# Scalar engine converts streamed weight tiles three ahead, instead of one, across all weight phases

A Trainium2 kernel in raw Bass, reviewed for correctness before it was run.

## The reference

~~~python
import jax, jax.numpy as jnp
from jax import lax
import numpy as np
D_MODEL = 2048
BATCH = 1
SEQ = 256
DEPTH = 1
CHUNK = 64
HEAD_DIM = 128
N_HEADS_A = 8
N_HEADS_B = 8
WIDTH_A = N_HEADS_A * HEAD_DIM
WIDTH_B = N_HEADS_B * HEAD_DIM
MIX_WIDTH = WIDTH_A + WIDTH_B
LEFT_CHUNKS = 8
BAND = (LEFT_CHUNKS + 1) * CHUNK
MAX_REL = 128
IDX_HEADS = 16
IDX_DIM = 64
TOPK_MAX = 256
Q_BLOCK = 128
ROPE_THETA = 500000.0
ROPE_FRACTION = 4
PEER_HEADS = 8
PEER_KEYS = 128
PEER_EXPERTS = PEER_KEYS * PEER_KEYS
PEER_QDIM = 256
PEER_TOPK = 16
PEER_BLOCK = 128
PLE_DIM = 256
IN_PROJ_WIDTH = 3 * WIDTH_A + 3 * WIDTH_B + IDX_HEADS * IDX_DIM + IDX_DIM + IDX_HEADS
EPS = 1e-6
kernel_name = "hybrid_chunk_relpos_dsa_peer_block"
def rms_norm(x, g):
    xf = x.astype(jnp.float32)
    y = xf * lax.rsqrt(jnp.mean(xf * xf, axis=-1, keepdims=True) + EPS)
    return (y * g.astype(jnp.float32)).astype(x.dtype)
def partial_rope(x, pos):
    rot = x.shape[-1] // ROPE_FRACTION
    half = rot // 2
    inv_freq = 1.0 / (ROPE_THETA ** (jnp.arange(half, dtype=jnp.float32) / half))
    ang = pos.astype(jnp.float32)[..., None] * inv_freq
    cos = jnp.cos(ang)[:, :, None, :]
    sin = jnp.sin(ang)[:, :, None, :]
    x1 = x[..., :half].astype(jnp.float32)
    x2 = x[..., half:rot].astype(jnp.float32)
    r1 = (x1 * cos - x2 * sin).astype(x.dtype)
    r2 = (x2 * cos + x1 * sin).astype(x.dtype)
    return jnp.concatenate([r1, r2, x[..., rot:]], axis=-1)
def split_offsets():
    sizes = (WIDTH_A, WIDTH_A, WIDTH_A, WIDTH_B, WIDTH_B, WIDTH_B,
             IDX_HEADS * IDX_DIM, IDX_DIM, IDX_HEADS)
    offs = []
    acc = 0
    for s in sizes[:-1]:
        acc += s
        offs.append(acc)
    return offs
def chunked_relpos_attention(q, k, v, rel_bias):
    B, S, H, d = q.shape
    nc = S // CHUNK
    qc = q.reshape(B, nc, CHUNK, H, d)
    pad = ((0, 0), (LEFT_CHUNKS * CHUNK, 0), (0, 0), (0, 0))
    kp = jnp.pad(k, pad).reshape(B, nc + LEFT_CHUNKS, CHUNK, H, d)
    vp = jnp.pad(v, pad).reshape(B, nc + LEFT_CHUNKS, CHUNK, H, d)
    band_idx = jnp.arange(nc)[:, None] + jnp.arange(LEFT_CHUNKS + 1)[None, :]
    kb = kp[:, band_idx].reshape(B, nc, BAND, H, d)
    vb = vp[:, band_idx].reshape(B, nc, BAND, H, d)
    s = jnp.einsum('bcqhd,bckhd->bhcqk', qc, kb, preferred_element_type=jnp.float32) * (d ** -0.5)
    dist = jnp.arange(CHUNK)[:, None] + LEFT_CHUNKS * CHUNK - jnp.arange(BAND)[None, :]
    dist = jnp.clip(dist, -MAX_REL, MAX_REL) + MAX_REL
    bias = rel_bias[:, dist].astype(jnp.float32)
    key_chunk = jnp.arange(nc)[:, None] - LEFT_CHUNKS + jnp.arange(LEFT_CHUNKS + 1)[None, :]
    valid = jnp.repeat(key_chunk >= 0, CHUNK, axis=1)
    s = s + bias[None, :, None]
    s = jnp.where(valid[None, None, :, None, :], s, -jnp.inf)
    pr = jax.nn.softmax(s, axis=-1)
    o = jnp.einsum('bhcqk,bckhd->bcqhd', pr.astype(vb.dtype), vb)
    return o.reshape(B, S, H * d)
def dsa_attention(q, k, v, q_idx, k_idx, w_idx):
    B, S, H, d = q.shape
    topk = min(TOPK_MAX, S // 4)
    nb = S // Q_BLOCK
    key_chunk = jnp.arange(S) // CHUNK
    def to_blocks(a):
        return a.reshape((B, nb, Q_BLOCK) + a.shape[2:]).swapaxes(0, 1)
    def block_fn(args):
        qb, qib, wb, start = args
        q_chunk = (start + jnp.arange(Q_BLOCK)) // CHUNK
        logits = jnp.einsum('bqhi,bsi->bqhs', qib, k_idx,
                            preferred_element_type=jnp.float32) * (IDX_DIM ** -0.5)
        score = jnp.einsum('bqh,bqhs->bqs', wb.astype(jnp.float32) * (IDX_HEADS ** -0.5),
                           jax.nn.relu(logits))
        admissible = key_chunk[None, :] <= q_chunk[:, None]
        score = jnp.where(admissible[None], score, -jnp.inf)
        _, sel = lax.top_k(score, topk)
        sel_ok = key_chunk[sel] <= q_chunk[None, :, None]
        ks = jax.vmap(lambda kk, ii: kk[ii])(k, sel)
        vs = jax.vmap(lambda vv, ii: vv[ii])(v, sel)
        att = jnp.einsum('bqhd,bqkhd->bqhk', qb, ks, preferred_element_type=jnp.float32) * (d ** -0.5)
        att = jnp.where(sel_ok[:, :, None, :], att, -jnp.inf)
        pr = jax.nn.softmax(att, axis=-1)
        return jnp.einsum('bqhk,bqkhd->bqhd', pr.astype(vs.dtype), vs)
    starts = jnp.arange(nb, dtype=jnp.int32) * Q_BLOCK
    out = lax.map(block_fn, (to_blocks(q), to_blocks(q_idx), to_blocks(w_idx), starts))
    return out.swapaxes(0, 1).reshape(B, S, H * d)
def peer_ffn(x, w_query, sub_keys, expert_u, expert_v):
    B, S, D = x.shape
    nb = S // PEER_BLOCK
    half = PEER_QDIM // 2
    xb = x.reshape(B, nb, PEER_BLOCK, D).swapaxes(0, 1)
    def block_fn(xt):
        qv = (xt @ w_query).reshape(B, PEER_BLOCK, PEER_HEADS, 2, half)
        s1 = jnp.einsum('bthd,nd->bthn', qv[..., 0, :], sub_keys[0], preferred_element_type=jnp.float32)
        s2 = jnp.einsum('bthd,nd->bthn', qv[..., 1, :], sub_keys[1], preferred_element_type=jnp.float32)
        v1, i1 = lax.top_k(s1, PEER_TOPK)
        v2, i2 = lax.top_k(s2, PEER_TOPK)
        cand = (v1[..., :, None] + v2[..., None, :]).reshape(B, PEER_BLOCK, PEER_HEADS, PEER_TOPK * PEER_TOPK)
        sc, ci = lax.top_k(cand, PEER_TOPK)
        e1 = jnp.take_along_axis(i1, ci // PEER_TOPK, axis=-1)
        e2 = jnp.take_along_axis(i2, ci % PEER_TOPK, axis=-1)
        expert = e1 * PEER_KEYS + e2
        g = jax.nn.softmax(sc, axis=-1)
        u_sel = expert_u[expert]
        v_sel = expert_v[expert]
        act = jax.nn.gelu(jnp.einsum('btd,bthkd->bthk', xt, u_sel, preferred_element_type=jnp.float32))
        coef = (g * act).astype(xt.dtype)
        return jnp.einsum('bthk,bthkd->btd', coef, v_sel)
    out = lax.map(block_fn, xb)
    return out.swapaxes(0, 1).reshape(B, S, D)
def setup_inputs(seed: int = 0) -> dict:
    key = jax.random.key(seed)
    ks = jax.random.split(key, 20)
    f32 = jnp.float32
    def nrm(k, shape, scale):
        return jax.random.normal(k, shape, f32) * scale
    def gain(k, shape):
        return 1.0 + 0.01 * jax.random.normal(k, shape, f32)
    x = jax.random.normal(ks[0], (BATCH, SEQ, D_MODEL), f32)
    p = jax.random.normal(ks[1], (DEPTH, BATCH, SEQ, PLE_DIM), f32)
    offset = jax.random.randint(ks[2], (BATCH, 1), 0, 1024, dtype=jnp.int32)
    positions = offset + jnp.arange(SEQ, dtype=jnp.int32)[None, :]
    return {
        "x": x,
        "p": p,
        "positions": positions,
        "norm_mix": gain(ks[3], (DEPTH, D_MODEL)),
        "w_in": nrm(ks[4], (DEPTH, D_MODEL, IN_PROJ_WIDTH), D_MODEL ** -0.5),
        "qk_norm_a": gain(ks[5], (DEPTH, 2, HEAD_DIM)),
        "qk_norm_b": gain(ks[6], (DEPTH, 2, HEAD_DIM)),
        "rel_bias": nrm(ks[7], (DEPTH, N_HEADS_A, 2 * MAX_REL + 1), 0.1),
        "w_out": nrm(ks[8], (DEPTH, MIX_WIDTH, D_MODEL), MIX_WIDTH ** -0.5),
        "norm_ffn": gain(ks[9], (DEPTH, D_MODEL)),
        "peer_query": nrm(ks[10], (DEPTH, D_MODEL, PEER_HEADS * PEER_QDIM), D_MODEL ** -0.5),
        "peer_sub_keys": nrm(ks[11], (DEPTH, 2, PEER_KEYS, PEER_QDIM // 2), (PEER_QDIM // 2) ** -0.5),
        "peer_u": nrm(ks[12], (DEPTH, PEER_EXPERTS, D_MODEL), D_MODEL ** -0.5),
        "peer_v": nrm(ks[13], (DEPTH, PEER_EXPERTS, D_MODEL), PEER_HEADS ** -0.5),
        "norm_ple": gain(ks[14], (DEPTH, D_MODEL)),
        "ple_gate": nrm(ks[15], (DEPTH, D_MODEL, D_MODEL), D_MODEL ** -0.5),
        "ple_proj": nrm(ks[16], (DEPTH, PLE_DIM, D_MODEL), PLE_DIM ** -0.5),
    }
def reference(x, p, positions, norm_mix, w_in, qk_norm_a, qk_norm_b, rel_bias, w_out,
              norm_ffn, peer_query, peer_sub_keys, peer_u, peer_v, norm_ple, ple_gate, ple_proj):
    B, S, _ = x.shape
    offs = split_offsets()
    h = x
    for i in range(DEPTH):
        hn = rms_norm(h, norm_mix[i])
        proj = hn @ w_in[i]
        qa, ka, va, qb, kb, vb, qi, ki, wi = jnp.split(proj, offs, axis=-1)
        qa = rms_norm(qa.reshape(B, S, N_HEADS_A, HEAD_DIM), qk_norm_a[i, 0])
        ka = rms_norm(ka.reshape(B, S, N_HEADS_A, HEAD_DIM), qk_norm_a[i, 1])
        va = va.reshape(B, S, N_HEADS_A, HEAD_DIM)
        out_a = chunked_relpos_attention(qa, ka, va, rel_bias[i])
        qb = partial_rope(rms_norm(qb.reshape(B, S, N_HEADS_B, HEAD_DIM), qk_norm_b[i, 0]), positions)
        kb = partial_rope(rms_norm(kb.reshape(B, S, N_HEADS_B, HEAD_DIM), qk_norm_b[i, 1]), positions)
        vb = vb.reshape(B, S, N_HEADS_B, HEAD_DIM)
        qi = partial_rope(qi.reshape(B, S, IDX_HEADS, IDX_DIM), positions)
        ki = partial_rope(ki[:, :, None, :], positions)[:, :, 0, :]
        out_b = dsa_attention(qb, kb, vb, qi, ki, wi)
        h = h + jnp.concatenate([out_a, out_b], axis=-1) @ w_out[i]
        h = h + peer_ffn(rms_norm(h, norm_ffn[i]), peer_query[i], peer_sub_keys[i], peer_u[i], peer_v[i])
        gate = jax.nn.sigmoid(rms_norm(h, norm_ple[i]) @ ple_gate[i])
        h = h + gate * (p[i] @ ple_proj[i])
    return h
_drawn_inputs = setup_inputs
def setup_inputs(seed=0):
    import zlib
    import numpy as np
    out = dict(_drawn_inputs(seed))
    spreads = {}
    factors = {'qk_norm_a': 8.0,
     'qk_norm_b': 7.147,
     'rel_bias': 3.004,
     'norm_ffn': 3.433,
     'norm_ple': 8.0}
    for name, (base, spread) in spreads.items():
        noise = np.random.default_rng([zlib.crc32(name.encode()), seed]).standard_normal(out[name].shape)
        drawn = base * np.exp(spread * noise) if base else spread * noise
        out[name] = __import__('jax').numpy.asarray(drawn.astype(out[name].dtype))
    for name, factor in factors.items():
        out[name] = (out[name] * factor).astype(out[name].dtype)
    return out
~~~

## The kernel before

This version passed the check below.

Parts that the change does not touch are left out, as marked.

~~~python
from contextlib import ExitStack
import numpy as np
import concourse.bass as bass
from concourse import mybir
F32 = mybir.dt.float32
F32R = mybir.dt.float32r
U32 = mybir.dt.uint32
I32 = mybir.dt.int32
ALU = mybir.AluOpType
ACT = mybir.ActivationFunctionType
AX = mybir.AxisListType
P = 128
T = 256
TT = T // P
D = 2048
KC = D // P
HD = 128
HALF = 1024
ROUND = 8
RAW, HI, LO = 4, 4, 2
NH = 16
IH, IDIM = 16, 64
CH = 64
TOPK = 64
PH, PN, PK = 8, 128, 16
NE1 = 128
EPS = 1e-6
THETA = 500000.0
SCALE = float(HD) ** -0.5
NEG = -1.0e30
TAKEN = -3.0e38
SMALL = 144
N_SMALL, N_PLAIN, N_QK = 8, 48, 64
N_OUT, N_QUERY, N_U, N_V, N_PROJ, N_GATE = 32, 32, 256, 256, 8, 32
B_SMALL = 0
B_PLAIN = B_SMALL + N_SMALL
B_QK = B_PLAIN + N_PLAIN
B_OUT = B_QK + N_QK
B_QUERY = B_OUT + N_OUT
B_U = B_QUERY + N_QUERY
B_V = B_U + N_U
B_PROJ = B_V + N_V
B_GATE = B_PROJ + N_PROJ
N_ALL = B_GATE + N_GATE
TAIL_ORDER = [0, 1, 2, 3] + list(range(6, 16)) + [4, 5]
class Tally:
    def __init__(self, eng, sem):
        self.eng, self.sem = eng, sem
        self.total, self.i, self.per, self.k = 0, None, 0, 0
    def enter(self, i, per):
        self.i, self.per, self.k = i, per, 0
    def leave(self, n):
        assert self.k == self.per, (self.k, self.per)
        self.total += n * self.per
        self.i = None
    def mark(self, ins):
        ins.then_inc(self.sem, 1)
        if self.i is None:
            self.total += 1
            return self.total
        self.k += 1
        return self.i * self.per + (self.total + self.k)
    def now(self):
        return self.total if self.i is None else self.i * self.per + (self.total + self.k)
    def seq(self, ins):
        self.eng.wait_ge(self.sem, self.mark(ins))
def layer_kernel(nc, xT, pT, pos, norms, head_gains, bias_a, subkeys,
                 w_small, w_plain, w_qk, w_out, w_query, w_u, w_v, w_proj, w_gate, out):
    ctx = ExitStack()
    with ctx:
        def sb(name, shape, dt=F32):
            return ctx.enter_context(nc.sbuf_tensor(name, shape, dt))
        def sem(name):
            return ctx.enter_context(nc.semaphore(name))
        big = sb("big", [P, NE1 * T])
        X1 = sb("x_hi", [P, KC, T], F32R)
        X2 = sb("x_lo", [P, KC, T], F32R)
        WR = sb("w_raw", [P, RAW, HALF])
        WL = sb("w_lo", [P, LO, HALF], F32R)
        OHA = WR[:, 2, :].rearrange("p (s n) -> p s n", n=P)
        OHB = WR[:, 3, :].rearrange("p (s n) -> p s n", n=P)
        IOTA = sb("iota_row", [P, P])
        WH = sb("w_hi", [P, HI, HALF], F32R)
        IDENT = sb("ident", [P, P])
        ONES = sb("ones", [P, P])
        RSTDB = sb("rstd_bcast", [P, T])
        TMP = sb("tmp", [P, 2, T])
        E1T = sb("e1_t", [P, T])
        E2T = sb("e2_t", [P, T])
        GT = sb("g_t", [P, T])
        GAIN = sb("gain", [P, 3, KC])
        MISC = sb("misc", [P, 24])
        RSTD1 = MISC[:, 0:2]
        SSC = MISC[:, 2:4]
        VAR = MISC[:, 4:6]
        RSC = MISC[:, 6:8]
        MHALF = MISC[:, 8:24]
        def view(off, *shape, dt=None):
            n = int(np.prod(shape))
            v = big[:, off:off + n]
            if dt is not None:
                v = v.bitcast(dt)
            if len(shape) == 2:
                v = v.rearrange("p (a b) -> p a b", b=shape[1])
            elif len(shape) == 3:
                v = v.rearrange("p (a b c) -> p a b c", b=shape[1], c=shape[2])
            return v
        XT = view(24576, KC, T)
        SQ0 = view(28672, 4, HALF)
        O_QI, O_VB, O_VA, O_QK, O_KI = 0, 2048, 4096, 6144, 14336
        QI = view(O_QI, TT, IH, IDIM)
        V_ = {8: view(O_VB, TT, HALF), 0: view(O_VA, TT, HALF)}
        KI = view(O_KI, TT, SMALL)
        POSI = view(14624, TT, dt=I32)
        POSF = view(14626, TT)
        ANG = view(14628, TT, 16)
        ANGK = view(14660, TT, 16)
        ANGA = view(14692, TT, 16)
        COS = view(14724, TT, 16)
        SIN = view(14756, TT, 16)
        COS8 = view(14788, TT, 8)
        SIN8 = view(14804, TT, 8)
        HG = view(15104, 4, HD)
        SS = view(15616, 4, TT, 8)
        RS = view(15680, 4, TT * 8)
        O_ROPE = 24576
        BIAS = view(15872, 8, 384)
        MASKB = view(18944, 384)
        SCORE = view(19328, 384)
        QIT = view(19712, 2, T)
        KIT = view(20224, T)
        RELU = view(20480, 2, 384)
        QKT = view(21248, 2, 512)
        S_ = view(22272, 2, 384)
        PR_ = view(23040, 2, 384)
        PT_ = view(23808, 2, 384)
        SMX = ctx.enter_context(nc.sbuf_tensor("softmax_small", [P, 2, 4], F32))
        T8 = ctx.enter_context(nc.sbuf_tensor("top8", [P, 8], F32))
        HT = view(0, KC, T)
        SQ = view(4096, T)
        SQACC = view(4352, T)
        QT = view(16384, 4, T)
        SALL = view(17408, TT, 2 * PH, PN)
        SUBK = view(21504, 2, PN)
        SC = view(21760, 2, PN)
# ... lines 146 to 149 left out
        IJU = view(22368, 2, PK, dt=U32)
        IJF = view(22400, 2, PK)
        C16 = view(22432, PK)
        CIU = view(22448, PK, dt=U32)
        CAND = view(22528, PK, PK)
        CAND2 = view(22784, PK * PK)
        OH = view(23040, PK, PK)
        TOK = view(23552, 3, TT * PH * PK)
        IOTA16 = view(24320, PK)
        GSUM = view(24336, TT * PH)
        SQ4 = view(10240, KC, T)
        PROJ = view(4608, KC, T)
        PTIN = view(9728, 2, T)
        ps = [ctx.enter_context(nc.psum_tensor(f"bank{b}", [P, 512], F32)) for b in range(8)]
        h_scratch = nc.dram_tensor("h_scratch", (P, KC, T), F32, kind="Internal").ap()
# ... lines 165 to 220 left out
        def _(sp):
            def load(slot, src, width):
                sp.dma_start(WR[:, slot % RAW, 0:width], src).then_inc(raw_ready[slot % RAW], 16)
            def stream(base, w, n, first=0):
                def tile(i, s):
                    sp.wait_ge(lo_ready, i * ROUND + (base + s + 1 - RAW))
                    load(s, w[bass.ds(i * ROUND + s, 1), :, :].rearrange("a p n -> p (a n)"), HALF)
                for s in range(first, ROUND if first else 0):
                    tile(0, s)
                with sp.Fori(1 if first else 0, n // ROUND) as i:
                    for s in range(ROUND):
                        tile(i, s)
# ... lines 233 to 244 left out
            sp.dma_start(BIAS, bias_a).then_inc(bias_loaded, 16)
            stream(B_PLAIN, w_plain, N_PLAIN)
            stream(B_QK, w_qk, N_QK)
            for s in range(RAW):
                sp.wait_ge(lo_ready, B_OUT + s + 1 - RAW)
# ... lines 250 to 272 left out
            for s in range(ROUND):
                sp.wait_ge(lo_ready, B_PROJ + s + 1 - RAW)
                load(s, w_proj[s], 512)
            stream(B_GATE, w_gate, N_GATE)
# ... lines 277 to 281 left out
        def _(pool):
# ... lines 283 to 285 left out
            nc.gpsimd.affine_select(out=IDENT[:, :], in_=IDENT[:, :], compare_op=ALU.not_equal, fill=1.0, base=0,
                                    pattern=[[-1, P]], channel_multiplier=1).then_inc(consts, 1)
            nc.gpsimd.iota(IOTA[:, :], pattern=[[1, P]], base=0, channel_multiplier=0,
                           allow_small_or_imprecise_dtypes=True).then_inc(iota_ready, 1)
            own.seq(nc.gpsimd.memset(MHALF, -0.5))
            def inv_rms(which):
                pool.wait_ge(ssc_ready, which)
                own.seq(nc.gpsimd.tensor_scalar(VAR, SSC, 1.0 / D, EPS, ALU.mult, ALU.add))
                nc.gpsimd.tensor_tensor(RSTD1 if which == 1 else RSC, VAR, MHALF[:, 0:2], ALU.pow).then_inc(rstd_ready, 1)
            inv_rms(1)
            def rope(t, heads, half, cos, sin, last_inc):
                x1, x2 = t[:, :, :, 0:half], t[:, :, :, half:2 * half]
                def tmp(j):
                    return view(O_ROPE + 256 * j, TT, heads, half)
                def bc(c):
                    return c.unsqueeze(2).broadcast_to([P, TT, heads, half])
                a, b, c, d = (tmp(j) for j in range(4))
                nc.gpsimd.tensor_tensor(a, x1, bc(cos), ALU.mult)
                nc.gpsimd.tensor_tensor(b, x2, bc(sin), ALU.mult)
                nc.gpsimd.tensor_tensor(c, x2, bc(cos), ALU.mult)
                own.seq(nc.gpsimd.tensor_tensor(d, x1, bc(sin), ALU.mult))
                own.mark(nc.gpsimd.tensor_tensor(x1, a, b, ALU.subtract))
                own.seq(nc.gpsimd.tensor_tensor(x2, c, d, ALU.add))
                if last_inc is not None:
                    pool.nop().then_inc(last_inc, 1)
            pool.wait_ge(x2_ready, KC)
            pool.wait_ge(sqsum_ready, 1)
            pool.wait_ge(trig_ready, 3)
            pool.wait_ge(xblk_evac, 1)
            rope(KI[:, :, 0:2 * IDIM].rearrange("p t (h d) -> p t h d", d=IDIM), 2, 8, COS8, SIN8, None)
            pool.wait_ge(xblk_evac, 3)
            rope(QI, IH, 8, COS8, SIN8, qi_roped)
            pool.wait_ge(hg_loaded, 16)
            for g in range(4):
                pool.wait_ge(xblk_evac, 7 + 2 * (g + 1))
                own.seq(nc.gpsimd.tensor_scalar(RS[:, g, :], SS[:, g, :, :].rearrange("p a b -> p (a b)"),
                                                1.0 / HD, EPS, ALU.mult, ALU.add))
                own.seq(nc.gpsimd.tensor_tensor(RS[:, g, :], RS[:, g, :], MHALF, ALU.pow))
                q3 = big[:, O_QK + 2048 * g:O_QK + 2048 * (g + 1)].rearrange("p (h d) -> p h d", d=HD)
                own.seq(nc.gpsimd.tensor_tensor(q3, q3, RS[:, g, :].unsqueeze(2).broadcast_to([P, TT * 8, HD]), ALU.mult))
                ins = nc.gpsimd.tensor_tensor(q3, q3, HG[:, g, :].unsqueeze(1).broadcast_to([P, TT * 8, HD]), ALU.mult)
                if g < 2:
                    own.seq(ins)
                    rope(big[:, O_QK + 2048 * g:O_QK + 2048 * (g + 1)].rearrange("p (t h d) -> p t h d", t=TT, d=HD),
                         8, 16, COS, SIN, qk_normed)
                else:
                    ins.then_inc(qk_normed, 1)
            pool.wait_ge(o_mm, NH)
            own.seq(nc.gpsimd.memset(SQACC, 0.0))
            with pool.Fori(0, KC) as i:
                own.enter(i, 2)
                pool.wait_ge(h_ready, i + 1)
                h = at(i)
                own.seq(nc.gpsimd.tensor_tensor(SQ, h, h, ALU.mult))
                own.seq(nc.gpsimd.tensor_tensor(SQACC, SQACC, SQ, ALU.add))
                own.leave(KC)
            pool.nop().then_inc(sq_done, 1)
            inv_rms(2)
            inv_rms(3)
        @block.scalar
        def _(act):
            own = Tally(act, act_own)
            def hi(s, n, width):
                act.wait_ge(raw_ready[s % RAW], wave(n, s % RAW))
                if not (isinstance(n, int) and n < HI):
                    act.wait_ge(pe_done, n + (1 - HI))
                nc.scalar.activation(WH[:, s % HI, 0:width], WR[:, s % RAW, 0:width], ACT.Copy).then_inc(hi_ready, 1)
            def wave(n, s):
                return 16 * (n // RAW + 1) if isinstance(n, int) else (n - s) * (16 // RAW) + 16
            act.wait_ge(norms_loaded, 16)
            for j in range(8):
                for k in (2 * j, 2 * j + 1):
                    if k % 4 == 0:
                        act.wait_ge(x_loaded[k // 4], 16)
                    nc.scalar.activation(X1[:, k, :], XT[:, k, :], ACT.Copy, scale=GAIN[:, 0, k:k + 1]).then_inc(x1_ready, 1)
                hi(j, j, 2 * SMALL)
            hi(0, B_PLAIN, HALF)
            for q in range(4):
                nc.scalar.activation(SQ0[:, q, :], XT[:, 4 * q:4 * q + 4, :].rearrange("p a b -> p (a b)"),
                                     ACT.Square).then_inc(sq_ready, 1)
            act.wait_ge(angles_ready, 1)
            own.mark(nc.scalar.activation(SIN, ANG, ACT.Sin))
            own.mark(nc.scalar.activation(COS, ANGA, ACT.Sin))
            act.wait_ge(act_own, own.total)
            nc.scalar.activation(COS8, COS[:, :, 0:16:2], ACT.Copy).then_inc(trig_ready, 1)
            nc.scalar.activation(SIN8, SIN[:, :, 0:16:2], ACT.Copy).then_inc(trig_ready, 1)
            act.nop().then_inc(trig_ready, 1)
            act.wait_ge(rstd_ready, 1)
            act.wait_ge(pe_done, B_PLAIN)
            for tt in range(TT):
                ins = nc.scalar.activation(KI[:, tt, :], ps[2 + tt][:, 0:SMALL], ACT.Copy, scale=RSTD1[:, tt:tt + 1])
            ins.then_inc(xblk_evac, 1)
            def evac_block(n_end, bank, dst, squares=None):
                act.wait_ge(pe_done, n_end)
                if squares is not None:
                    act.wait_ge(act_own, own.now())
                for tt in range(TT):
                    if squares is not None:
                        for hh in range(4):
                            own.mark(nc.scalar.activation(SQJ[:, 4 * tt + hh, :], ps[bank + tt][:, hh * HD:(hh + 1) * HD], ACT.Square,
                                                 scale=RSTD1[:, tt:tt + 1], accum_out=squares(tt, hh)))
                    ins = nc.scalar.activation(dst(tt), ps[bank + tt][:, :], ACT.Copy, scale=RSTD1[:, tt:tt + 1])
                ins.then_inc(xblk_evac, 1)
            SQJ = view(28672, 8, HD)
            with act.Fori(0, 3) as i:
                for u in range(1, 17):
                    hi(u % ROUND, i * 16 + (B_PLAIN + u), HALF)
                    if u % 8 == 0:
                        b = u // 8 - 1
                        evac_block(i * 16 + (B_PLAIN + u), 2 * b,
                                   lambda tt: big[:, bass.ds(i * 2048 + (tt * 1024 + b * 512), 512)])
            with act.Fori(0, 4) as i:
                own.enter(i, 16)
                for u in range(1, 17):
                    hi(u % ROUND, i * 16 + (B_QK + u), HALF)
                    if u % 8 == 0:
                        b = u // 8 - 1
                        evac_block(i * 16 + (B_QK + u), 2 * b,
                                   lambda tt: big[:, bass.ds(i * 2048 + (O_QK + tt * 1024 + b * 512), 512)],
                                   lambda tt, hh: big[:, bass.ds(i * 16 + (15616 + tt * 8 + b * 4 + hh), 1)])
                own.leave(4)
            act.wait_ge(it_mm, 1)
            nc.scalar.activation(KIT, ps[4][:, 0:T], ACT.Copy).then_inc(it_ready, 1)
            def qi_evac(pr):
                act.wait_ge(it_mm, pr + 2)
                if pr >= 2:
                    act.wait_ge(lg_mm, 2 * (pr - 1))
                nc.scalar.activation(QIT[:, pr % 2, :], ps[5 - pr % 2][:, 0:T], ACT.Copy).then_inc(it_ready, 1)
            qi_evac(0)
            for pr in range(IH // 2):
                if pr + 1 < IH // 2:
                    qi_evac(pr + 1)
                for h in (2 * pr, 2 * pr + 1):
                    act.wait_ge(lg_mm, h + 1)
                    if h >= 2:
                        act.wait_ge(acc_done, h - 1)
                    nc.scalar.activation(RELU[:, h % 2, :], ps[6 + h % 2][:, 0:384], ACT.Relu,
                                         scale=float(IDIM) ** -0.5 * float(IH) ** -0.5).then_inc(relu_ready, 1)
            def qkt(j):
                act.wait_ge(qk_tr, j + 1)
                if j >= 2:
                    act.wait_ge(s_mm, j - 1)
                nc.scalar.activation(QKT[:, j % 2, :], ps[4 * (j % 2)][:, :], ACT.Copy).then_inc(qkt_ready, 1)
            qkt(0)
            qkt(1)
            for j in range(NH):
                s = j % 2
                act.wait_ge(s_ready, j + 1)
                if j >= 2:
                    act.wait_ge(pt_tr, j - 1)
                nc.scalar.activation(PR_[:, s, 0:128], S_[:, s, 0:128], ACT.Exp, bias=SMX[:, s, 0:1],
                                     accum_out=SMX[:, s, 2:3]).then_inc(exp_ready, 1)
                nc.scalar.activation(PR_[:, s, 128:384], S_[:, s, 128:384], ACT.Exp, bias=SMX[:, s, 1:2],
                                     accum_out=SMX[:, s, 3:4]).then_inc(exp_ready, 1)
                if j + 2 < NH:
                    qkt(j + 2)
                act.wait_ge(pt_tr, j + 1)
                nc.scalar.activation(PT_[:, s, :], ps[4 * s + 2][:, 0:384], ACT.Copy).then_inc(pt_ready, 1)
                act.wait_ge(o_mm, j + 1)
                nc.scalar.activation(X1[:, j, :], ps[4 * s + 3][:, 0:T], ACT.Copy).then_inc(o1_ready, 1)
            with act.Fori(0, N_OUT // ROUND) as i:
                for u in range(1, ROUND + 1):
                    hi(u % ROUND, i * ROUND + (B_OUT + u), HALF)
            act.wait_ge(pe_done, B_QUERY)
            for k in range(KC):
                act.wait_ge(h_ready, k + 1)
                nc.scalar.activation(X1[:, k, :], HT[:, k, :], ACT.Copy, scale=GAIN[:, 1, k:k + 1]).then_inc(x1_ready, 1)
            def s_evac(i, m):
                act.wait_ge(sk_mm, i * 4 + (m + 1))
                nc.scalar.activation(
                    SALL[:, :, bass.ds(i * 4 + m, 1), :].rearrange("p t a n -> p t (a n)"),
                    ps[4 + m][:, 0:T].rearrange("p (t n) -> p t n", t=TT), ACT.Copy).then_inc(sall_ready, 1)
            for u in range(1, ROUND + 1):
                hi(u % ROUND, B_QUERY + u, HALF)
                if u == 5:
                    act.wait_ge(bc_mm, 1)
                    nc.scalar.activation(RSTDB[:, :], ps[7][:, 0:T], ACT.Copy).then_inc(rstdb_ready, 1)
            for m in range(4):
                s_evac(0, m)
            with act.Fori(1, N_QUERY // ROUND) as i:
                for u in range(1, ROUND + 1):
                    hi(u % ROUND, i * ROUND + (B_QUERY + u), HALF)
                for m in range(4):
                    s_evac(i, m)
            def gelu_units(i):
                for u in range(1, ROUND + 1):
                    hi(u % ROUND, i * ROUND + (B_U + u), HALF)
                    if u % 2 == 0:
                        m = u // 2 - 1
                        act.wait_ge(tmp_ready, i * 4 + (4 + m + 1))
                        nc.scalar.activation(at(i * 4 + m), TMP[:, m % 2, :],
                                             ACT.Gelu_apprx_tanh).then_inc(act_ready, 1)
            act.wait_ge(h_stored, 16)
            act.nop().then_inc(act_ready, 2)
            with act.Fori(0, 16) as i:
                gelu_units(i)
            act.wait_ge(graw_ready, 1)
            nc.scalar.activation(TOK[:, 2, :], TOK[:, 2, :], ACT.Exp).then_inc(gexp_ready, 1)
            for w in range(3):
                act.wait_ge(tok_mm, w + 1)
                nc.scalar.activation((E1T, E2T, GT)[w][:, :], ps[4 + w][:, 0:T], ACT.Copy).then_inc(tokt_ready, 1)
            with act.Fori(16, 32) as i:
                gelu_units(i)
            def c1(i, slot):
                nc.scalar.activation(X1[:, slot, :], at(i), ACT.Copy).then_inc(c1_ready, 1)
            act.wait_ge(g_done, 64)
            c1(0, 0)
            with act.Fori(0, N_V // ROUND - 1) as i:
                for u in range(1, ROUND + 1):
                    if u % 2 == 0:
                        c1(i * 4 + u // 2, (u // 2) % 4)
                    hi(u % ROUND, i * ROUND + (B_V + u), HALF)
            for u in range(1, ROUND + 1):
                if u % 2 == 0 and u < ROUND:
                    c1(NE1 - 4 + u // 2, u // 2)
                hi(u % ROUND, B_V + N_V - ROUND + u, HALF if u < ROUND else 512)
            act.wait_ge(p_loaded, 16)
            nc.scalar.activation(X1[:, 4:6, :], PTIN, ACT.Copy).then_inc(p1_ready, 1)
            for u in range(1, ROUND + 1):
                hi(u % ROUND, B_PROJ + u, 512 if u < ROUND else HALF)
                act.wait_ge(pe_done, B_PROJ + u)
                for m in (2 * u - 2, 2 * u - 1):
                    nc.scalar.activation(PROJ[:, m, :], ps[m % 4][:, 0:T], ACT.Copy).then_inc(proj_evac, 1)
                for k in TAIL_ORDER[2 * u - 2:2 * u]:
                    act.wait_ge(h3_ready, k + 1)
                    nc.scalar.activation(X1[:, k, :], HT[:, k, :], ACT.Copy, scale=GAIN[:, 2, k:k + 1]).then_inc(x1_ready, 1)
                    nc.scalar.activation(SQ4[:, k, :], HT[:, k, :], ACT.Square).then_inc(sq4_ready, 1)
            for u in range(1, 6):
                hi(u % ROUND, B_GATE + u, HALF)
            act.wait_ge(bc_mm, 2)
            nc.scalar.activation(RSTDB[:, :], ps[7][:, 0:T], ACT.Copy).then_inc(rstdb_ready, 1)
            def sig(m, s):
                act.wait_ge(gtmp_ready, m + 1)
                nc.scalar.activation(TMP[:, s, :], TMP[:, s, :], ACT.Sigmoid).then_inc(sig_ready, 1)
            for u in range(6, N_GATE):
                hi(u % ROUND, B_GATE + u, HALF)
                if u % 2 == 0:
                    sig(u // 2 - 3, (u // 2 - 3) % 2)
            for m in range(13, 16):
                sig(m, m % 2)
        @block.vector
        def _(dve):
            own = Tally(dve, dve_own)
            def lo(s, n, width):
                dve.wait_ge(hi_ready, n + 1)
                if not (isinstance(n, int) and n < LO):
                    dve.wait_ge(pe_done, n + (1 - LO))
                nc.vector.tensor_tensor(WL[:, s % LO, 0:width], WR[:, s % RAW, 0:width], WH[:, s % HI, 0:width].bitcast(F32),
                                        ALU.subtract).then_inc(lo_ready, 1)
            dve.wait_ge(norms_loaded, 16)
            for j in range(8):
                for k in (2 * j, 2 * j + 1):
                    dve.wait_ge(x1_ready, k + 1)
                    nc.vector.scalar_tensor_tensor(out=X2[:, k, :], in0=XT[:, k, :], scalar=GAIN[:, 0, k:k + 1],
                                                   in1=X1[:, k, :].bitcast(F32), op0=ALU.mult,
                                                   op1=ALU.subtract).then_inc(x2_ready, 1)
                lo(j, j, 2 * SMALL)
            lo(0, B_PLAIN, HALF)
            dve.wait_ge(sq_ready, 4)
            sq = SQ0.rearrange("p a b -> p (a b)")
            for w in (2048, 1024, 512):
                own.seq(nc.vector.tensor_tensor(sq[:, 0:w], sq[:, 0:w], sq[:, w:2 * w], ALU.add))
            nc.vector.tensor_tensor(sq[:, 0:256], sq[:, 0:256], sq[:, 256:512], ALU.add).then_inc(sqsum_ready, 1)
            dve.wait_ge(pos_loaded, 16)
            own.seq(nc.vector.tensor_copy(POSF, POSI))
            freq = np.float32(1.0) / np.power(np.float32(THETA), np.arange(16, dtype=np.float32) / np.float32(16))
            for f in range(16):
                ins = nc.vector.tensor_scalar(ANG[:, :, f], POSF, float(freq[f]), None, ALU.mult)
                own.mark(ins)
            dve.wait_ge(dve_own, own.total)
            MAGIC = float(1.5 * 2 ** 23)
            own.seq(nc.vector.tensor_scalar(ANGK, ANG, float(1 / (2 * np.pi)), MAGIC, ALU.mult, ALU.add))
            own.seq(nc.vector.tensor_scalar(ANGK, ANGK, -MAGIC, None, ALU.add))
            two_pi = 2 * np.pi
            c1 = 6.28125
            c2 = float(np.float32(int((two_pi - c1) * 2 ** 21) / 2 ** 21))
            c3 = float(np.float32(two_pi - c1 - c2))
            for c in (c1, c2, c3):
                own.seq(nc.vector.scalar_tensor_tensor(out=ANG, in0=ANGK, scalar=-c, in1=ANG, op0=ALU.mult, op1=ALU.add))
            lim = float(np.float32(3.1415925))
            own.seq(nc.vector.tensor_scalar(ANG, ANG, lim, -lim, ALU.min, ALU.max))
            own.seq(nc.vector.tensor_scalar(ANGK, ANG, -1.0, None, ALU.mult))
            own.seq(nc.vector.tensor_tensor(ANGA, ANG, ANGK, ALU.max))
            nc.vector.tensor_scalar(ANGA, ANGA, -1.0, float(np.pi / 2), ALU.mult, ALU.add).then_inc(angles_ready, 1)
            dve.wait_ge(ss_mm, 1)
            nc.vector.tensor_copy(SSC, ps[4][:, 0:2]).then_inc(ssc_ready, 1)
            for base, n in ((B_PLAIN, 3), (B_QK, 4)):
                with dve.Fori(0, 2 * n) as i:
                    for u in range(1, ROUND + 1):
                        lo(u % ROUND, i * ROUND + (base + u), HALF)
            dve.wait_ge(bias_loaded, 16)
            own.mark(nc.vector.memset(BIAS[0:CH, :, 64:128], NEG))
            own.mark(nc.vector.memset(BIAS[0:CH, :, 320:384], NEG))
            own.mark(nc.vector.memset(SCORE, 0.0))
            dve.wait_ge(dve_own, own.total)
            for h in range(IH):
                dve.wait_ge(relu_ready, h + 1)
                o1 = nc.vector.scalar_tensor_tensor(out=SCORE[:, 0:128], in0=RELU[:, h % 2, 0:128],
                                                    scalar=KI[:, 0, 128 + h:129 + h], in1=SCORE[:, 0:128],
                                                    op0=ALU.mult, op1=ALU.add)
                own.mark(o1)
                o2 = nc.vector.scalar_tensor_tensor(out=SCORE[:, 128:384], in0=RELU[:, h % 2, 128:384],
                                                    scalar=KI[:, 1, 128 + h:129 + h], in1=SCORE[:, 128:384],
                                                    op0=ALU.mult, op1=ALU.add)
                own.seq(o2)
# ... lines 591 to 599 left out
            def scores(j):
                s = j % 2
                dve.wait_ge(s_mm, j + 1)
                if j >= 2:
                    dve.wait_ge(exp_ready, 2 * (j - 1))
                extra = BIAS[:, j, :] if j < 8 else MASKB
                own.seq(nc.vector.scalar_tensor_tensor(out=S_[:, s, :], in0=ps[4 * s + 1][:, 0:384], scalar=SCALE,
                                                       in1=extra, op0=ALU.mult, op1=ALU.add))
# ... lines 608 to 706 left out
            ROUTE_STEPS = 13
# ... lines 708 to 763 left out
            for u in range(1, ROUND + 1):
                if u % 2 == 0 and u < ROUND:
                    c2(NE1 - 4 + u // 2, u // 2)
                lo(u % ROUND, B_V + N_V - ROUND + u, HALF if u < ROUND else 512)
            dve.wait_ge(p1_ready, 1)
            nc.vector.tensor_tensor(X2[:, 4:6, :], PTIN, X1[:, 4:6, :].bitcast(F32), ALU.subtract).then_inc(p2_ready, 1)
            dve.wait_ge(ht_back, 16)
            dve.wait_ge(pe_done, B_PROJ)
            for k in range(KC):
                nc.vector.tensor_tensor(HT[:, k, :], ps[k // 2][:, (k % 2) * T:(k % 2 + 1) * T], HT[:, k, :],
                                        ALU.add).then_inc(h3_ready, 1)
            for u in range(1, ROUND + 1):
                lo(u % ROUND, B_PROJ + u, 512 if u < ROUND else HALF)
                for j in (2 * u - 2, 2 * u - 1):
                    x2_part(TAIL_ORDER[j], 2, 2 * KC + j + 1)
# ... lines 779 to 804 left out
        def _(pe):
            mm = nc.tensor.matmul
            def x_half(s, n, width, kk0, banks, cols, chunk_waits=False):
                pe.wait_ge(hi_ready, n + 1)
                for part in (1, 2):
                    w = WH[:, s % HI, :] if part == 1 else WL[:, s % LO, :]
                    if part == 2:
                        pe.wait_ge(lo_ready, n + 1)
                    for kk in range(2):
# ... lines 814 to 816 left out
                        for tt in range(TT):
                            for xpart in ((X1, X2) if part == 1 else (X1,)):
                                ins = mm(ps[banks + tt][:, 0:cols], xpart[:, k, tt * P:(tt + 1) * P],
                                         w[:, kk * cols:(kk + 1) * cols],
# ... lines 821 to 830 left out
            def block_pair(i, base, first_block):
                for b in range(2):
                    if isinstance(i, int):
                        need = first_block + b - 1
                        if need > 0:
                            pe.wait_ge(xblk_evac, need)
                    else:
                        pe.wait_ge(xblk_evac, i * 2 + (first_block + b - 1))
                    for j in range(8):
                        x_half(j, i * 16 + (base + b * 8 + j), HALF, 2 * j, 2 * b, 512)
            block_pair(0, B_PLAIN, 1)
            with pe.Fori(1, 3) as i:
                block_pair(i, B_PLAIN, 1)
            with pe.Fori(0, 4) as i:
                block_pair(i, B_QK, 7)
            pe.wait_ge(qi_roped, 1)
            for tt in range(TT):
# ... lines 848 to 873 left out
            def transposes(j):
                if j >= 2:
                    pe.wait_ge(qkt_ready, j - 1)
                g0, hh = (2, j) if j < 8 else (0, j - 8)
                for g in range(2):
                    for tt in range(TT):
# ... lines 880 to 895 left out
            for j in range(NH):
                s = j % 2
                v = V_[0] if j < 8 else V_[8]
                hh = j % 8
                pe.wait_ge(p_ready, j + 1)
# ... lines 901 to 915 left out
            def unit(i, base, m, bank, xa, xb, chunks=None):
                for hf in range(2):
# ... lines 918 to 920 left out
                    for kk in range(8):
                        if chunks is not None:
                            pe.wait_ge(x2_ready, chunks + 8 * hf + kk + 1)
                        for xpart in (xa, xb):
                            mm(ps[bank][:, 0:T], WH[:, s % HI, kk * P:(kk + 1) * P], xpart[:, 8 * hf + kk, :],
                               start=(hf == 0 and kk == 0 and xpart is xa), stop=False)
                    pe.wait_ge(lo_ready, n + 1)
# ... lines 928 to 951 left out
            for m in range(4):
                pe.wait_ge(h_ready, KC - 3 + m)
                unit(0, B_QUERY, m, m, X1, X2, chunks=KC if m == 0 else None)
                if m == 0:
                    pe.wait_ge(sq_done, 1)
# ... lines 957 to 996 left out
            def v_units(i, peeled):
                for m in range(4):
                    pe.wait_ge(c2_ready, i * 4 + (m + 1))
                    for hf in range(2):
# ... lines 1001 to 1003 left out
                        for j in range(8):
                            k = 8 * hf + j
                            dst = ps[k // 2][:, (k % 2) * T:(k % 2 + 1) * T]
                            mm(dst, WH[:, s % HI, j * P:(j + 1) * P], X1[:, m, :],
                               start=(peeled and m == 0 and k % 2 == 0), stop=False, skip_group_check=True)
                            mm(dst, WH[:, s % HI, j * P:(j + 1) * P], X2[:, m, :], start=False, stop=False,
                               skip_group_check=True)
                        pe.wait_ge(lo_ready, n + 1)
# ... lines 1012 to 1022 left out
            for u in range(ROUND):
                n = B_PROJ + u
                pe.wait_ge(lo_ready, n + 1)
                for q in range(2):
# ... lines 1027 to 1029 left out
                    c = [slice((2 * q + kk) * P, (2 * q + kk + 1) * P) for kk in range(2)]
                    parts = [t for kk in range(2) for t in ((WH[:, u % HI, c[kk]], X1[:, 4 + kk, :]),
                                                            (WH[:, u % HI, c[kk]], X2[:, 4 + kk, :]),
                                                            (WL[:, u % LO, c[kk]], X1[:, 4 + kk, :]))]
                    for j, (a, b) in enumerate(parts):
# ... lines 1035 to 1044 left out
            for m in range(16):
                if m < 4:
                    pe.wait_ge(proj_evac, 13 + m)
                else:
                    pe.wait_ge(gtmp_ready, m - 3)
                unit(m // 4, B_GATE, m % 4, m % 4, X1, X2)
                if m == 0:
                    spread(2)
def kernel(x, p, positions, norm_mix, w_in, qk_norm_a, qk_norm_b, rel_bias, w_out, norm_ffn, peer_query,
# ... lines 1054 to 1059 left out
    A = 1024
# ... lines 1061 to 1094 left out
    args = [nc.dram_tensor(n, a.shape, mybir.dt.from_np(a.dtype), kind="ExternalInput").ap() for n, a in arrays.items()]
    out = nc.dram_tensor("out", (P, KC, T), F32, kind="ExternalOutput").ap()
# ... lines 1097 to 1100 left out
~~~

## The change

The scalar engine rounds each streamed weight tile into the four-slot `WH` ring, and between tiles it evacuates PSUM, applies activations and prepares operands. This version lets the rounding lead by `AHEAD = HI - 1` tiles, so the tensor engine has converted weights in hand while the scalar engine does that other work. Two extra conversions are issued at the start. The loop ranges, evacuation points, GELU indices and `c1` copies are shifted so that each tile is still converted once, in order.

~~~diff
--- before.py
+++ after.py
@@ -41,8 +41,9 @@
 B_V = B_U + N_U
 B_PROJ = B_V + N_V
 B_GATE = B_PROJ + N_PROJ
 N_ALL = B_GATE + N_GATE
+AHEAD = HI - 1
 TAIL_ORDER = [0, 1, 2, 3] + list(range(6, 16)) + [4, 5]
 class Tally:
     def __init__(self, eng, sem):
         self.eng, self.sem = eng, sem
@@ -359,8 +360,9 @@
                         act.wait_ge(x_loaded[k // 4], 16)
                     nc.scalar.activation(X1[:, k, :], XT[:, k, :], ACT.Copy, scale=GAIN[:, 0, k:k + 1]).then_inc(x1_ready, 1)
                 hi(j, j, 2 * SMALL)
             hi(0, B_PLAIN, HALF)
+            hi(1, B_PLAIN + 1, HALF)
             for q in range(4):
                 nc.scalar.activation(SQ0[:, q, :], XT[:, 4 * q:4 * q + 4, :].rearrange("p a b -> p (a b)"),
                                      ACT.Square).then_inc(sq_ready, 1)
             act.wait_ge(angles_ready, 1)
@@ -369,8 +371,9 @@
             act.wait_ge(act_own, own.total)
             nc.scalar.activation(COS8, COS[:, :, 0:16:2], ACT.Copy).then_inc(trig_ready, 1)
             nc.scalar.activation(SIN8, SIN[:, :, 0:16:2], ACT.Copy).then_inc(trig_ready, 1)
             act.nop().then_inc(trig_ready, 1)
+            hi(2, B_PLAIN + 2, HALF)
             act.wait_ge(rstd_ready, 1)
             act.wait_ge(pe_done, B_PLAIN)
             for tt in range(TT):
                 ins = nc.scalar.activation(KI[:, tt, :], ps[2 + tt][:, 0:SMALL], ACT.Copy, scale=RSTD1[:, tt:tt + 1])
@@ -387,21 +390,21 @@
                     ins = nc.scalar.activation(dst(tt), ps[bank + tt][:, :], ACT.Copy, scale=RSTD1[:, tt:tt + 1])
                 ins.then_inc(xblk_evac, 1)
             SQJ = view(28672, 8, HD)
             with act.Fori(0, 3) as i:
-                for u in range(1, 17):
+                for u in range(AHEAD, 16 + AHEAD):
                     hi(u % ROUND, i * 16 + (B_PLAIN + u), HALF)
-                    if u % 8 == 0:
+                    if u % 8 == AHEAD - 1:
                         b = u // 8 - 1
-                        evac_block(i * 16 + (B_PLAIN + u), 2 * b,
+                        evac_block(i * 16 + (B_PLAIN + 8 * (b + 1)), 2 * b,
                                    lambda tt: big[:, bass.ds(i * 2048 + (tt * 1024 + b * 512), 512)])
             with act.Fori(0, 4) as i:
                 own.enter(i, 16)
-                for u in range(1, 17):
+                for u in range(AHEAD, 16 + AHEAD):
                     hi(u % ROUND, i * 16 + (B_QK + u), HALF)
-                    if u % 8 == 0:
+                    if u % 8 == AHEAD - 1:
                         b = u // 8 - 1
-                        evac_block(i * 16 + (B_QK + u), 2 * b,
+                        evac_block(i * 16 + (B_QK + 8 * (b + 1)), 2 * b,
                                    lambda tt: big[:, bass.ds(i * 2048 + (O_QK + tt * 1024 + b * 512), 512)],
                                    lambda tt, hh: big[:, bass.ds(i * 16 + (15616 + tt * 8 + b * 4 + hh), 1)])
                 own.leave(4)
             act.wait_ge(it_mm, 1)
@@ -443,9 +446,9 @@
                 nc.scalar.activation(PT_[:, s, :], ps[4 * s + 2][:, 0:384], ACT.Copy).then_inc(pt_ready, 1)
                 act.wait_ge(o_mm, j + 1)
                 nc.scalar.activation(X1[:, j, :], ps[4 * s + 3][:, 0:T], ACT.Copy).then_inc(o1_ready, 1)
             with act.Fori(0, N_OUT // ROUND) as i:
-                for u in range(1, ROUND + 1):
+                for u in range(AHEAD, ROUND + AHEAD):
                     hi(u % ROUND, i * ROUND + (B_OUT + u), HALF)
             act.wait_ge(pe_done, B_QUERY)
             for k in range(KC):
                 act.wait_ge(h_ready, k + 1)
@@ -454,25 +457,25 @@
                 act.wait_ge(sk_mm, i * 4 + (m + 1))
                 nc.scalar.activation(
                     SALL[:, :, bass.ds(i * 4 + m, 1), :].rearrange("p t a n -> p t (a n)"),
                     ps[4 + m][:, 0:T].rearrange("p (t n) -> p t n", t=TT), ACT.Copy).then_inc(sall_ready, 1)
-            for u in range(1, ROUND + 1):
+            for u in range(AHEAD, ROUND + AHEAD):
                 hi(u % ROUND, B_QUERY + u, HALF)
-                if u == 5:
+                if u == 6:
                     act.wait_ge(bc_mm, 1)
                     nc.scalar.activation(RSTDB[:, :], ps[7][:, 0:T], ACT.Copy).then_inc(rstdb_ready, 1)
             for m in range(4):
                 s_evac(0, m)
             with act.Fori(1, N_QUERY // ROUND) as i:
-                for u in range(1, ROUND + 1):
+                for u in range(AHEAD, ROUND + AHEAD):
                     hi(u % ROUND, i * ROUND + (B_QUERY + u), HALF)
                 for m in range(4):
                     s_evac(i, m)
             def gelu_units(i):
-                for u in range(1, ROUND + 1):
+                for u in range(AHEAD, ROUND + AHEAD):
                     hi(u % ROUND, i * ROUND + (B_U + u), HALF)
                     if u % 2 == 0:
-                        m = u // 2 - 1
+                        m = u // 2 - 2
                         act.wait_ge(tmp_ready, i * 4 + (4 + m + 1))
                         nc.scalar.activation(at(i * 4 + m), TMP[:, m % 2, :],
                                              ACT.Gelu_apprx_tanh).then_inc(act_ready, 1)
             act.wait_ge(h_stored, 16)
@@ -489,29 +492,31 @@
             def c1(i, slot):
                 nc.scalar.activation(X1[:, slot, :], at(i), ACT.Copy).then_inc(c1_ready, 1)
             act.wait_ge(g_done, 64)
             c1(0, 0)
+            c1(1, 1)
             with act.Fori(0, N_V // ROUND - 1) as i:
-                for u in range(1, ROUND + 1):
+                for u in range(AHEAD, ROUND + AHEAD):
                     if u % 2 == 0:
                         c1(i * 4 + u // 2, (u // 2) % 4)
                     hi(u % ROUND, i * ROUND + (B_V + u), HALF)
-            for u in range(1, ROUND + 1):
+            for u in range(AHEAD, ROUND + AHEAD):
                 if u % 2 == 0 and u < ROUND:
                     c1(NE1 - 4 + u // 2, u // 2)
                 hi(u % ROUND, B_V + N_V - ROUND + u, HALF if u < ROUND else 512)
             act.wait_ge(p_loaded, 16)
             nc.scalar.activation(X1[:, 4:6, :], PTIN, ACT.Copy).then_inc(p1_ready, 1)
             for u in range(1, ROUND + 1):
-                hi(u % ROUND, B_PROJ + u, 512 if u < ROUND else HALF)
+                n = u + AHEAD - 1
+                hi(n % ROUND, B_PROJ + n, 512 if n < ROUND else HALF)
                 act.wait_ge(pe_done, B_PROJ + u)
                 for m in (2 * u - 2, 2 * u - 1):
                     nc.scalar.activation(PROJ[:, m, :], ps[m % 4][:, 0:T], ACT.Copy).then_inc(proj_evac, 1)
                 for k in TAIL_ORDER[2 * u - 2:2 * u]:
                     act.wait_ge(h3_ready, k + 1)
                     nc.scalar.activation(X1[:, k, :], HT[:, k, :], ACT.Copy, scale=GAIN[:, 2, k:k + 1]).then_inc(x1_ready, 1)
                     nc.scalar.activation(SQ4[:, k, :], HT[:, k, :], ACT.Square).then_inc(sq4_ready, 1)
-            for u in range(1, 6):
+            for u in range(AHEAD, 6):
                 hi(u % ROUND, B_GATE + u, HALF)
             act.wait_ge(bc_mm, 2)
             nc.scalar.activation(RSTDB[:, :], ps[7][:, 0:T], ACT.Copy).then_inc(rstdb_ready, 1)
             def sig(m, s):
~~~

## The check

The check is the build for the chip, then a run in the instruction-level simulator with its race detector on. The run must end, and the outputs must be finite and agree with the reference within bounds. The ways it can end:

A. it passes
B. a data race: two accesses to the same memory (SBUF, PSUM or DRAM) that nothing orders, a PSUM bank conflict among them
C. a semaphore race: a wait that different increments can meet, or an increment or clear that is not ordered with a wait and can change what the wait sees
D. deadlock or hang: instructions wait on each other for ever, whether the build finds the cycle, the simulator stops, or the run times out
E. NaN or inf turns up in an output or on the way
F. wrong values: finite, but they differ from the reference by more than the check allows
G. a read of memory that was never written or still holds another tile's data, or an access out of bounds
H. the build refuses the kernel: no space, an operand or instruction that the hardware rules do not allow, or a check of the builder such as low-precision accumulation
I. the chip stops the program with an error

## The review, before the run

**Ring rules.**
- `hi(n)` waits for `pe_done >= n + (1 - HI)`, so tile n-4 has been consumed before its `WH` slot is rewritten.
- `lo(n-4)` read that slot, and the tensor engine waits for `lo_ready` before finishing tile n-4, so that reader is covered too.
- Raw tile n is loaded after `lo(n-4)`. A lead of three fits four slots in steady state.
- `s` and `n` stay congruent modulo 4, so `wave` remains an exact load count.

**Start.**
- `hi(1, B_PLAIN + 1)` is n=9. It needs `pe_done` 6 and raw tile 9, which needs `lo(5)`.
- n=10 needs `pe_done` 7 and `lo(6)`.
- The small tiles need none of the squares or trig that follow on the scalar engine. Safe.

**Plain and QK.**
- u runs 3..18 and u%8==2 gives 10 and 18, so b is 0 and 1. The waits are on base+8 and base+16, as before.
- `hi(10)` needs only base+7, before the evacuation wait. The 16 `own` marks per trip are unchanged.
- The last trip converts `B_OUT`+0..2. The visible loop over `range(RAW)` paces those tiles by `lo_ready`. Safe.

**Query.**
- The `RSTDB` copy moves behind `hi(6)`, which needs `pe_done` `B_QUERY`+3 and `lo(2)`.
- That is fine if the vector engine does `lo(2)` before it first waits on `rstdb_ready`. That code is not shown, so some doubt remains.

**U loop.**
- u=4, 6, 8, 10 give m=0..3, so each GELU is done once.
- In mid-stream, `hi(10)` needs `pe_done` 7 and `lo(6)`. Neither depends on GELU 3. Safe.

**V, PROJ and GATE.**
- `c1(4)` into slot 0 follows `hi(7)`, so `pe_done` is at least `B_V`+4 and unit 0 is finished.
- `c1` covers 0..127 exactly once. PROJ n=3..10 and gate 3..31 have no gap or repeat.

**U to V boundary: the place that deserves the least trust.** The last trip, i=31, now converts n = `B_U`+251..258. The final three are `B_V`+0, +1 and +2. Before the change only `B_V`+0 was converted here, and `B_V`+1 and +2 came after `act.wait_ge(g_done, 64)`.

Raw slots 2 and 3 are not free at this point: `OHA = WR[:, 2, :]...` and `OHB = WR[:, 3, :]...`.
- Their shape (eight 128-wide rows), `E1T/E2T/GT` and the 64 counts of `g_done` fit one-hot operands for a gate phase of four tokens per step.
- That phase must scale `at(i)` for every i, because `c1` reads the scaled values after `g_done`. So it cannot start its multiplies until the GELU for `at(127)` has been written.
- The U stream uses all four raw slots to its end, so the one-hots can go in only after U.

In the passing version V tile 2 was read from `WR[2]` after the gate phase. Its load therefore had to follow the last one-hot use. The `first` argument of `stream`, which skips tiles already loaded, fits this arrangement. The sync engine's code is not in the diff, so that ordering still holds.

Trace of the new tail at i=31, u=10:
1. The scalar engine issues `hi(2, B_V + 2)`, which waits on `raw_ready[2]` for the load of V tile 2.
2. That load waits for the gate phase to release slot 2.
3. The gate phase needs the last `act_ready`, from the GELU with m=3 writing `at(127)`.
4. That GELU is the next instruction after the blocked `hi` in the same in-order scalar stream.

The cycle is scalar → sync load → gate phase → scalar. Loads into slot 2 are counted in order, so no earlier load can satisfy the wait. PSUM holds only eight banks, so the gate matmuls cannot finish all 64 steps without the multiplies. If fewer V tiles are preloaded, the block comes one tile sooner, at `B_V`+1.

No unordered write shows up: every ring access keeps its wait. Numerics and shapes are unchanged. The remaining doubt is that the sync lines and the gate phase are not shown.

Chances: A 6%, B 3%, C 1%, D 87%, E 0.5%, F 1%, G 0.5%, H 0.5%, I 0.5%.

Forecast: D.

## The result

The version deadlocked.

~~~text
DeadlockException: Deadlock detected!
simulate(): machine quiescent with 47 timeline(s) still parked — deadlock:
  core 0 I-2033: parked on SemWait { wait: SyncWait { sync_type: semaphore, id: 102, ant_name: Some("raw_ready2"), wait_mode: sem_ge_reg, wait_value: None, wait_reg: Some("Activation_tmp_2007") }, receive_overhead_ns: 4 }
  core 0 I-3485: parked on SemWait { wait: SyncWait { sync_type: semaphore, id: 156, ant_name: Some("act_ready"), wait_mode: sem_ge_imm, wait_value: Some(130), wait_reg: None }, receive_overhead_ns: 7 }
  core 0 I-3486: parked on DeviceAcquire { device: Engine { engine: DVE, component: WAIT_STAGE }, role: OTHER, parts: DeviceParts { mask: 65535, mode: 0 } }
  core 0 I-3487: parked on DeviceAcquire { device: Engine { engine: DVE, component: WAIT_STAGE }, role: OTHER, parts: DeviceParts { mask: 65535, mode: 0 } }
  core 0 I-3488: parked on DeviceAcquire { device: Engine { engine: DVE, component: WAIT_STAGE }, role: OTHER, parts: DeviceParts { mask: 65535, mode: 0 } }
  core 0 I-3489: parked on DeviceAcquire { device: Engine { engine: DVE, component: WAIT_STAGE }, role: OTHER, parts: DeviceParts { mask: 65535, mode: 0 } }
  core 0 I-3490: parked on DeviceAcquire { device: Engine { engine: DVE, component: WAIT_STAGE }, role: OTHER, parts: DeviceParts { mask: 65535, mode: 0 } }
  core 0 I-3491: parked on DeviceAcquire { device: Engine { engine: DVE, component: WAIT_STAGE }, role: OTHER, parts: DeviceParts { mask: 65535, mode: 0 } }
  core 0 I-3492: parked on DeviceAcquire { device: Engine { engine: DVE, component: WAIT_STAGE }, role: OTHER, parts: DeviceParts { mask: 65535, mode: 0 } }
  core 0 I-3494: parked on DeviceAcquire { device: Engine { engine: DVE, component: WAIT_STAGE }, role: OTHER, parts: DeviceParts { mask: 65535, mode: 0 } }
  core 0 I-6795: parked on DeviceAcquire { device: Engine { engine: PE, component: WAIT_STAGE }, role: OTHER, parts: DeviceParts { mask: 65535, mode: 0 } }
  core 0 I-6795: parked on SemWait { wait: SyncWait { sync_type: semaphore, id: 163, ant_name: Some("oh_ready"), wait_mode: sem_ge_imm, wait_value: Some(1), wait_reg: None }, receive_overhead_ns: 29 }
  core 0 I-6796: parked on DeviceAcquire { device: Engine { engine: PE, component: WAIT_STAGE }, role: OTHER, parts: DeviceParts { mask: 65535, mode: 0 } }
  core 0 I-6797: parked on DeviceAcquire { device: Engine { engine: PE, component: WAIT_STAGE }, role: OTHER, parts: DeviceParts { mask: 65535, mode: 0 } }
[cut]
~~~

## The repair

A later version passed the same check. Against the failing version:

~~~diff
--- before.py
+++ after.py
@@ -464,42 +464,45 @@
                     act.wait_ge(bc_mm, 1)
                     nc.scalar.activation(RSTDB[:, :], ps[7][:, 0:T], ACT.Copy).then_inc(rstdb_ready, 1)
             for m in range(4):
                 s_evac(0, m)
             with act.Fori(1, N_QUERY // ROUND) as i:
                 for u in range(AHEAD, ROUND + AHEAD):
                     hi(u % ROUND, i * ROUND + (B_QUERY + u), HALF)
                 for m in range(4):
                     s_evac(i, m)
-            def gelu_units(i):
+            def gelu_units(i, last=False):
                 for u in range(AHEAD, ROUND + AHEAD):
-                    hi(u % ROUND, i * ROUND + (B_U + u), HALF)
+                    if not (last and u == ROUND + 2):
+                        hi(u % ROUND, i * ROUND + (B_U + u), HALF)
                     if u % 2 == 0:
                         m = u // 2 - 2
                         act.wait_ge(tmp_ready, i * 4 + (4 + m + 1))
                         nc.scalar.activation(at(i * 4 + m), TMP[:, m % 2, :],
                                              ACT.Gelu_apprx_tanh).then_inc(act_ready, 1)
             act.wait_ge(h_stored, 16)
             act.nop().then_inc(act_ready, 2)
             with act.Fori(0, 16) as i:
                 gelu_units(i)
             act.wait_ge(graw_ready, 1)
             nc.scalar.activation(TOK[:, 2, :], TOK[:, 2, :], ACT.Exp).then_inc(gexp_ready, 1)
             for w in range(3):
                 act.wait_ge(tok_mm, w + 1)
                 nc.scalar.activation((E1T, E2T, GT)[w][:, :], ps[4 + w][:, 0:T], ACT.Copy).then_inc(tokt_ready, 1)
-            with act.Fori(16, 32) as i:
+            with act.Fori(16, 31) as i:
                 gelu_units(i)
+            gelu_units(31, last=True)
             def c1(i, slot):
                 nc.scalar.activation(X1[:, slot, :], at(i), ACT.Copy).then_inc(c1_ready, 1)
             act.wait_ge(g_done, 64)
             c1(0, 0)
             c1(1, 1)
+            hi(2, B_V + 2, HALF)
             with act.Fori(0, N_V // ROUND - 1) as i:
                 for u in range(AHEAD, ROUND + AHEAD):
                     if u % 2 == 0:
                         c1(i * 4 + u // 2, (u // 2) % 4)
                     hi(u % ROUND, i * ROUND + (B_V + u), HALF)
             for u in range(AHEAD, ROUND + AHEAD):
                 if u % 2 == 0 and u < ROUND:
                     c1(NE1 - 4 + u // 2, u // 2)
                 hi(u % ROUND, B_V + N_V - ROUND + u, HALF if u < ROUND else 512)
~~~

## Which parts matter

Each of these was run through the same check:

- only the part of the repair at lines 473 to 475 (from `def gelu_units(i):`) of the failing version: deadlocked, as before
- only the part of the repair at lines 497 to 497 (from `with act.Fori(0, N_V // ROUND - 1) as i:`) of the failing version: deadlocked, as before
- the repair without its part at lines 490 to 492 (from `with act.Fori(16, 32) as i:`) of the failing version: deadlocked, as before
- the repair without its part at lines 497 to 497 (from `with act.Fori(0, N_V // ROUND - 1) as i:`) of the failing version: deadlocked, as before

## Why

**The fault.** The changed range in `gelu_units`, `for u in range(AHEAD, ROUND + AHEAD):`, combines with the unchanged placement of `hi` ahead of the GELU in the same trip. `AHEAD` is 3, so u runs 3..10. The code gives `B_U` = 184 and `B_V` = 440.

In trip i=31 the last three conversions are `B_U`+256, +257 and +258, which are V tiles 0, 1 and 2. Before the change the trip ended at u=8 with V tile 0. V tiles 1 and 2 came after `act.wait_ge(g_done, 64)`.

V tile 2 is n = 442, raw slot 2. That slot is also `OHA = WR[:, 2, :].rearrange(...)`. The wait is for `wave` = (442 - 2)·4 + 16 = 1776, exactly the 111th load into that slot, so no earlier load can meet it.

**Order in each stream.**
- Scalar: at i=31, u=10 the wait on `raw_ready[2]` stands before the GELU with m=3, which writes `at(127)` and raises `act_ready`. The earlier increments are 2 from the `nop` and 127 GELUs, so 129. This GELU would make 130.
- Vector: a wait for `act_ready` of 130 (I-3485) is parked, and the instructions after it are held in the `DVE` `WAIT_STAGE`.
- Tensor: parked on `oh_ready` >= 1 (I-6795), so it is still waiting for the first one-hot.
- Sync: the load of V tile 2 into slot 2. Its line is left out. It must come after the one-hot phase, because the slot holds the one-hots until then.

The scalar engine therefore waits for the load, the load for the one-hot phase, that phase for the vector engine, and the vector engine for a GELU behind the blocked scalar wait. I-2033, parked on `raw_ready2` with its value in a register, matches a conversion inside a `Fori`.

**The repair.** It has three parts. Runs without the second and without the third deadlocked; the first defines the parameter `last` that the second passes, and leaving it out was not run.
- Lines 473 to 475 add the skip `if not (last and u == ROUND + 2):`. Alone it deadlocked: nothing passes `last=True`, so the emitted program is unchanged.
- Lines 490 to 492 peel trip 31 out of the `Fori` and call `gelu_units(31, last=True)`. Without this part the run deadlocked, because the skip is decided when the program is built and never takes effect.
- Line 497 is the hunk that adds `hi(2, B_V + 2, HALF)` after `act.wait_ge(g_done, 64)`. Alone it deadlocked, since the scalar engine blocks before reaching it. Without it the run also deadlocked. By the code, V tile 2 is then never converted, so `hi_ready` stays one short for good and the last tile's `dve.wait_ge(hi_ready, n + 1)` cannot be met. Where that run stopped is not printed.

This is a cure. No wait is dropped, V tile 2 is still converted once, and the conversion now follows the phase that frees its slot. V tiles 0 and 1 stay ahead of the GELU, so their loads do not depend on the gate phase. The cost is lookahead on one tile.

The other shifted lines (plain and QK evacuation points, `if u == 6`, the second early `c1`, PROJ and GATE numbering) remain in the passing version. They have nothing to do with the deadlock.

**Not settled.** The sync engine's exact wait before loading slots 2 and 3, and the lines that raise `oh_ready`, are not shown. Issuing the last GELU ahead of `hi` in trip 31 would also remove the scalar link of the cycle; not run.

## On a chip

Yes, it would hang: the scalar engine would wait for a load that depends on its own next activation, until the execute timeout. The Trainium skill's "PSUM — Partial Sum Buffer" page states that the ScalarE queue is strictly first-in first-out, and "Debugging Trainium Hangs" lists an unsatisfiable set of semaphore waits as a cause of hangs. The cycle itself rests on the code and the simulator's message, and no chip run is shown.

## The review in hindsight

The review was right in both letter and place. The step that decided it was to list which tiles the longer lead pulls across the U to V boundary ("The final three are `B_V`+0, +1 and +2"). It then compared their raw slots with the aliases `OHA` and `OHB`. From there it followed the in-order scalar stream: "That GELU is the next instruction after the blocked `hi`". The message names `raw_ready2`, and the repair skips exactly that conversion.

It also inferred the hidden load's order from the passing version, since V tile 2 could not have been read from `WR[2]` after the one-hots otherwise. The fallback, that the block might come at `B_V`+1, was not needed: the repaired version keeps that conversion ahead of the GELU and passes.

One argument was superfluous. "PSUM holds only eight banks, so the gate matmuls cannot finish all 64 steps without the multiplies" covers the case in which the matmuls run ahead of the multiplies. The message shows the tensor engine still waiting for `oh_ready` of 1 and the vector engine for `act_ready` of 130, so no one-hot had yet been signalled on `oh_ready`, and that case did not arise.

## What to carry to other kernels

When a change deepens the lookahead of a streamed ring, write out which tiles each phase's last trip now touches, and check whether a slot of those tiles is lent to something else at the boundary. If such a slot is freed only by a phase that needs a later instruction of the same in-order engine, the early wait closes a cycle, even though the ring's own counts are right. A tile taken out of the early part has to be put back after the slot is released: leaving it out also deadlocked here.
